# A change to a kernel

A Trainium2 kernel in raw Bass. Each change is traced through the code before it is run; then its result is given, and at the end why.

## The inputs

From the reference program:

~~~python
D_MODEL = 2048
BATCH = 1
SEQ = 256
DEPTH = 1
GRID_W = 64
CTX_LEN = 256
MIX_WIDTH = D_MODEL
ATT_WIDTH = MIX_WIDTH // 2
RWKV_WIDTH = MIX_WIDTH - ATT_WIDTH
ATT_HEAD_DIM = 128
N_Q_HEADS = ATT_WIDTH // ATT_HEAD_DIM
N_KV_HEADS = 2
GQA_GROUP = N_Q_HEADS // N_KV_HEADS
KV_WIDTH = N_KV_HEADS * ATT_HEAD_DIM
WINDOW = 128
BLOCK = 128
ROPE_BASE = 10000.0
RWKV_HEAD_DIM = 64
N_RWKV_HEADS = RWKV_WIDTH // RWKV_HEAD_DIM
LORA_W = 64
LORA_A = 64
LORA_G = 128
N_DIR = 2
ATT_IN = ATT_WIDTH + 2 * KV_WIDTH
RWKV_IN = 3 * RWKV_WIDTH + N_DIR * (LORA_W + LORA_A) + LORA_G
IN_WIDTH = ATT_IN + RWKV_IN
D_FF = 4 * D_MODEL
N_MOD = 6
NORM_EPS = 1e-6
GN_EPS = 64e-5
kernel_name = 'hybrid_swa_rwkv7_diffusion_block'
_drawn_inputs = setup_inputs
def setup_inputs(seed: int = 0) -> dict:
    key = jax.random.key(seed)
    ks = jax.random.split(key, 32)
    L, D, R = DEPTH, D_MODEL, RWKV_WIDTH
    f32 = jnp.float32
    def nrm(k, shape, scale):
        return jax.random.normal(k, shape, f32) * scale
    def gain(k, shape):
        return 1.0 + nrm(k, shape, 0.02)
    return {
        'x': nrm(ks[0], (BATCH, SEQ, D), 1.0),
        'c': nrm(ks[1], (BATCH, D), 1.0),
        'ctx': nrm(ks[2], (BATCH, CTX_LEN, D), 1.0),
        'c_ctx': nrm(ks[3], (D,), 1.0),
        'w_ada': nrm(ks[4], (L, D, N_MOD * D), D ** -0.5),
        'b_ada': nrm(ks[5], (L, N_MOD * D), 0.01),
        'g_pre_mix': gain(ks[6], (L, D)),
        'g_post_mix': gain(ks[7], (L, D)),
        'g_pre_mlp': gain(ks[8], (L, D)),
        'g_post_mlp': gain(ks[9], (L, D)),
        'w_in': nrm(ks[10], (L, D, IN_WIDTH), D ** -0.5),
        'attn_sink': nrm(ks[11], (L, N_Q_HEADS), 0.5),
        'rwkv_mu_prev': jax.random.uniform(ks[12], (L, RWKV_IN), f32, 0.0, 0.5),
        'rwkv_mu_next': jax.random.uniform(ks[13], (L, RWKV_IN), f32, 0.0, 0.5),
        'rwkv_w0': nrm(ks[14], (L, N_DIR, R), 0.5),
        'rwkv_w2': nrm(ks[15], (L, N_DIR, LORA_W, R), 0.5 * LORA_W ** -0.5),
        'rwkv_a0': nrm(ks[16], (L, N_DIR, R), 0.5),
        'rwkv_a2': nrm(ks[17], (L, N_DIR, LORA_A, R), 0.5 * LORA_A ** -0.5),
        'rwkv_g2': nrm(ks[18], (L, LORA_G, R), LORA_G ** -0.5),
        'rwkv_k_k': 0.85 + nrm(ks[19], (L, R), 0.05),
        'rwkv_k_a': 1.0 + nrm(ks[20], (L, R), 0.05),
        'rwkv_r_k': nrm(ks[21], (L, N_RWKV_HEADS, RWKV_HEAD_DIM), 0.1),
        'rwkv_ln_w': gain(ks[22], (L, R)),
        'rwkv_ln_b': nrm(ks[23], (L, R), 0.01),
        'w_out': nrm(ks[24], (L, D, D), D ** -0.5),
        'w_mlp_in': nrm(ks[25], (L, D, D_FF), D ** -0.5),
        'w_mlp_out': nrm(ks[26], (L, D_FF, D), D_FF ** -0.5),
    }
def setup_inputs(seed=0):
    import zlib
    import numpy as np
    out = dict(_drawn_inputs(seed))
    spreads = {}
    factors = {'b_ada': 3.135,
     'g_pre_mix': 3.761,
     'g_post_mix': 4.946,
     'g_pre_mlp': 19.216,
     'g_post_mlp': 60.556,
     'attn_sink': 8.0,
     'rwkv_ln_w': 113.61,
     'rwkv_ln_b': 200.0,
     'rwkv_k_k': 4.992}
    for name, (base, spread) in spreads.items():
        noise = np.random.default_rng([zlib.crc32(name.encode()), seed]).standard_normal(out[name].shape)
        drawn = base * np.exp(spread * noise) if base else spread * noise
        out[name] = jnp.asarray(drawn.astype(out[name].dtype))
    for name, factor in factors.items():
        out[name] = (out[name] * factor).astype(out[name].dtype)
    return out
~~~

## The kernel

This version passes the check below. Parts that the changes do not touch are left out, as marked.

~~~python
from contextlib import ExitStack
import numpy as np
import concourse.bass as bass
from concourse import mybir
F32 = mybir.dt.float32
F32R = mybir.dt.float32r
ALU = mybir.AluOpType
ACT = mybir.ActivationFunctionType
AX = mybir.AxisListType
P = 128
D = 2048
KT = D // P
SEQ, CTX = 256, 256
TOK = CTX + SEQ
NQ, NKV, HD = 8, 2, 128
GQ = NQ // NKV
# ... lines 17 to 21 left out
L = 64
NCH = TOK // L
HC = NCH // 2
# ... lines 25 to 75 left out
        self.eng, self.sem, self.base, self.n = eng, sem, 0, 0
# ... lines 77 to 87 left out
def build_program(nc, x, c, ctx_tok, c_ctx, w_ada, b_ada, g_pre_mix, g_post_mix, g_pre_mlp, g_post_mlp,
# ... lines 89 to 91 left out
    with stack:
        sem = lambda name: stack.enter_context(nc.semaphore(name))
        PS = [stack.enter_context(nc.psum_tensor(f"bank{b}", [P, 512], F32)) for b in range(8)]
# ... lines 95 to 192 left out
        zz = [ga.place(f"zz{d}", [P, NCH, P]) for d in range(2)]
        assert ga.at >= ta.at
        bda = [ga.place(f"bda{d}", [P, NCH, P]) for d in range(2)]
        bdk = [ga.place(f"bdk{d}", [P, NCH, P]) for d in range(2)]
        bdb = [ga.place(f"bdb{d}", [P, NCH, P]) for d in range(2)]
        aak = [ga.place(f"aak{d}", [P, NCH, P]) for d in range(2)]
# ... lines 199 to 202 left out
        vt = gh.place("vt", [P, NCH, P])
# ... lines 204 to 218 left out
        S_ = [gh.place(f"S{d}", [P, P]) for d in range(2)]
        U_ = [gh.place(f"U{d}", [P, P]) for d in range(2)]
        P_ = [gh.place(f"P{d}", [P, P]) for d in range(2)]
# ... lines 222 to 255 left out
        e_zero, e_bias, e_acc, e_red, e_gt = (sem("gate_zeroed"), sem("gate_bias_landed"), sem("gate_block_added"),
                                              sem("gate_partitions_summed"), sem("gate2_ready"))
        prm_T, prm_done = sem("params_transposed"), sem("params_in_columns")
        silu_sig, silu_done = sem("silu_sigmoid"), sem("silu_ready")
        row_out, row_T, mod_done = sem("mod_row_out"), sem("mod_transposed"), sem("mod_in_columns")
        ss_done, sq_done, xhat_done = sem("squares_summed"), sem("root_done"), sem("tokens_normed")
        xT_done, hm_done, hh_done, hl_done = sem("tokens_transposed"), sem("modulated"), sem("h_high"), sem("h_low")
        whi_ready, wlo_ready, w_used = sem("weights_high"), sem("weights_low"), sem("weights_used")
        ctx_out, rot_out = sem("context_kv_out"), sem("latent_qkv_out")
        kT_done, kT_out = sem("k_transposed"), sem("kT_out")
        slab_base, slab_done = sem("slab_base"), sem("slab_shifted")
        dve_s, act_s, pool_s = sem("vector_chain"), sem("scalar_chain"), sem("gpsimd_chain")
        a_qh, a_qT, a_qTo, a_sc, a_lg = sem("q_head_copied"), sem("q_transposed"), sem("qT_out"), sem("scores_done"), sem("negmax_ready")
        a_ex, a_pr, a_pT, a_pTo, a_o, a_oo = sem("exps_done"), sem("probs_ready"), sem("probs_transposed"), sem("pT_out"), sem("att_product"), sem("att_out")
        g_w, g_pc, g_kq, g_nr, g_rt, g_kk = sem("lora_landed"), sem("tile_params"), sem("k_squares"), sem("k_norms"), sem("k_roots"), sem("kk_ready")
        g_lo, g_sg, g_cum, g_ex, g_gg = sem("lora_products"), sem("sigmoids"), sem("decay_sums"), sem("decay_exps"), sem("gate_out")
        g_sa, g_bb, g_bd, g_ba = sem("rates_by_k"), sem("block_b_ready"), sem("operands_ready"), sem("block_a_ready")
        g_vb, g_am, g_ae, g_tr, g_to = sem("v_blocks"), sem("chunk_products"), sem("chunk_masked"), sem("tilde_transposed"), sem("tilde_out")
# ... lines 274 to 280 stand in the diff
        r_yb, r_bo, r_gg, r_mu, r_sq, r_bm, r_var, r_vt, r_sd, ft_done = (
            sem("y_out"), sem("bonus_ready"), sem("gate_kept"), sem("y_means"), sem("y_squares"), sem("means_read"),
            sem("y_variances"), sem("y_var_eps"), sem("y_roots"), sem("tile_done"))
        ft_init = sem("zero_blocks")
        t_lora = sem("lora_inputs")
        d_mh, d_ml = sem("mix_high"), sem("mix_low")
        hl_pool = sem("h_low_odd")
        d_out, d_ss, d_rt, d_xh = sem("out_evacuated"), sem("out_squares"), sem("out_roots"), sem("x1_normed")
        d_gp, d_dg, d_gm, d_gt, d_x, d_x1 = sem("gpost_landed"), sem("gate_diag"), sem("gate_rows"), sem("gate_ready"), sem("x_again"), sem("x1_ready")
        d_tr, d_hm, d_hh, d_hl = sem("x1_transposed"), sem("x1_modulated"), sem("h2_high"), sem("h2_low")
        e_re, e_ff = sem("mlp_relu"), sem("mlp_squared")
        f_fh, f_fl = sem("ff_high"), sem("ff_low")
        o_out, o_ss, o_rt, o_fin, o_st = (sem("mlp_evacuated"), sem("mlp_squares"), sem("mlp_root"), sem("result_ready"),
                                          sem("result_stored"))
        a_rc = sem("sums_inverted")
        pe_go, pool_go = sem("tensor_goes_on"), sem("gpsimd_goes_on")
        x_var, r_yc = sem("token_variances"), sem("y_centred")
        def chunk(d, n):
            return n if d == 0 else HC * (n // HC) + HC - 1 - n % HC
        DVE_LINKS = 21
        LBANK = (4, 6, 0, 1)
# ... lines 302 to 364 left out
        def _(pool):
# ... lines 366 to 391 left out
            for t in (*bda, *bdk, *bdb, vbd):
# ... lines 393 to 413 left out
            def turn(i, prep):
                if prep:
# ... lines 416 to 418 left out
                for d in range(2):
                    pool.wait_ge(g_bd, 2 * i + d + 1)
                    for h, hs in enumerate(halves):
                        copy(bda[d][hs, :, hs], ar[d][hs, :, 0:L], g_ba, 6 * i + 3 * d + h + 1)
                    copy(rch[d][:, :, :], ar[d][:, HC:NCH, L:P], g_ba, 6 * i + 3 * d + 3)
                if prep:
# ... lines 425 to 447 left out
        def _(act):
# ... lines 449 to 478 left out
            for b in range(8):
                A(modrow[:, b * 512:(b + 1) * 512], PS[b][0:2, :], ACT.Copy).then_inc(row_out, 1)
            for kt in range(KT):
# ... lines 482 to 484 left out
                A(hth[:, kt, :], hmod[:, kt % 4, :], ACT.Copy).then_inc(hh_done, 1)
            def high(m, i=0, n=SLOT):
# ... lines 487 to 493 left out
                A(whi[s][:, 0:n], raw[s][:, 0:n], ACT.Copy).then_inc(whi_ready, 1)
# ... lines 495 to 501 left out
            for t in range(2):
                A(ktk[:, t, :], PS[t][:, 0:256], ACT.Copy).then_inc(ctx_out, 1)
                A(vtk[:, t, :], PS[t][:, 256:512], ACT.Copy).then_inc(ctx_out, 1)
            def base(q, i, dst, mu, last=False):
                if not last:
# ... lines 507 to 511 left out
                A(dst, PS[q % 2][:, 0:n], ACT.Copy, scale=mu).then_inc(slab_base, 1)
# ... lines 513 to 524 left out
            for j in range(2):
                e = 2 * (turns - 1) + j
                base(q0 + j + 2 * (turns - 1), 0, s_kv[:, e, :], mu0[:, T_K + e:T_K + e + 1], last=j == 1)
            act.wait_ge(m_acc, M_GROUPS * KT)
            for g in range(NKV):
                act.wait_ge(kT_done, g + 1)
                A(ktr[:, g, :], PS[g][:, :], ACT.Copy).then_inc(kT_out, 1)
            act.wait_ge(s_sink, 16)
            def queries_out(h):
                act.wait_ge(a_qT, h + 2)
                A(qT[:, :, :].rearrange("p a n -> p (a n)"), PS[2][:, 0:256], ACT.Copy, scale=float(HD) ** -0.5).then_inc(a_qTo, 1)
# ... lines 536 to 541 left out
            def head(h, j, ahead=3):
                for t in range(2):
                    act.wait_ge(a_pT, 2 * h + t + 1)
                    A(pT[:, t, :], PS[5 + t][:, :], ACT.Copy).then_inc(a_pTo, 1)
# ... lines 546 to 550 left out
                A(mixt[:, bass.ds(h, 1), :].rearrange("p a n -> p (a n)"), PS[7][:, 0:SEQ], ACT.Copy).then_inc(a_oo, 1)
# ... lines 552 to 562 left out
            def prep_square(t):
                act.wait_ge(g_pc, t + 1)
                if not fresh(t):
                    act.wait_ge(g_cum, 2 * t)
                A(sgt[0][:, :], s_kv[:, bass.ds(t, 1), :].rearrange("p a n -> p (a n)"), ACT.Square, scale=pc[:, C_KK:C_KK + 1]).then_inc(g_kq, 1)
            def prep_root(t):
                act.wait_ge(g_nr, t + 1)
                if not fresh(t):
                    act.wait_ge(g_kb, 2 * t)
                A(kd[0][:, :], PS[2][:, :], ACT.Sqrt).then_inc(g_rt, 1)
            def prep_sigmoid(t, k):
                act.wait_ge(g_lo, 5 * t + k + 1)
                if k == 2 and not fresh(t):
                    act.wait_ge(g_bb, 4 * t)
                A((sgt, sat)[k // 2][k % 2][:, :], PS[(5, 7, 2, 5)[k]][:, :], ACT.Sigmoid, bias=pc[:, C_W0 + k:C_W0 + k + 1]).then_inc(g_sg, 1)
            def prep_exp(t, d):
                act.wait_ge(g_cum, 2 * t + d + 1)
                if not fresh(t):
                    act.wait_ge(g_el, 2 * t)
                o = 1 - d
                A(ep[d][:, :, o:o + L], cum[d][:, :].rearrange("p (c t) -> p c t", t=L), ACT.Exp, scale=-DECAY).then_inc(g_ex, 1)
                act.wait_ge(g_ex, 4 * t + 2 * d + 1)
                A(cum[d][:, :], cum[d][:, :], ACT.Exp, scale=DECAY).then_inc(g_ex, 1)
            def prep_gate(t):
                act.wait_ge(g_lo, 5 * t + 5)
# ... lines 588 to 595 stand in the diff
                    act.wait_ge(c_so, 2 * (NCH - 1) * i)
                act.wait_ge(g_ex, 4 * i + 4)
                for d in range(2):
                    A(elast[d][:, :], ep[d][:, :, L if d == 0 else 0], ACT.Copy).then_inc(g_el, 1)
                for q, (d, k, g) in enumerate(TURNED):
                    act.wait_ge(g_tr, 10 * i + q + 1)
                    A((bkt, bbt)[k][d][:, HC * g:HC * g + HC, :], PS[4 + q % 2 * 2][:, :], ACT.Copy).then_inc(g_to, 1)
# ... lines 603 to 614 stand in the diff
                act.wait_ge(g_el, 2 * i + 2)
                for n in range(NCH):
                    for d in range(2):
# ... lines 618 to 624 stand in the diff
                            A(Se[d][:, :], S_[d][:, :], ACT.Copy, scale=elast[d][:, ck:ck + 1]).then_inc(c_se, 1)
                    if read and n == 1:
                        read_square(i - 1)
                    if read and n == 3:
                        read_root(i - 1)
                    if n == 5:
                        move(i)
            def move(i):
                if not fresh(i):
                    act.wait_ge(ft_done, i)
                act.wait_ge(r_bo, i + 1)
                act.wait_ge(r_gg, i + 1)
                A(yb[:, 1, :], bonus[:, :], ACT.Copy).then_inc(r_mv, 1)
                A(gg[:, :], ggh[:, :], ACT.Copy).then_inc(r_mv, 1)
            def read_square(r):
                act.wait_ge(r_yc, r + 1)
                A(yq[:, 0, :], yb[:, 0, :], ACT.Square).then_inc(r_sq, 1)
            def read_root(r):
                act.wait_ge(r_vt, r + 1)
                A(yq[:, 0, :], yq[:, 1, :], ACT.Sqrt).then_inc(r_sd, 1)
            prep_square(0)
            for n in range(NCH):
                for step in PREP.get(n, ()):
# ... lines 648 to 652 left out
            def mix_high(t):
                A(h2h[:, 4 * t:4 * t + 4, :], mixt[:, 4 * t:4 * t + 4, :], ACT.Copy).then_inc(d_mh, 1)
# ... lines 655 to 687 left out
            for kt in range(KT):
                act.wait_ge(d_hm, kt + 1)
                A(h2h[:, kt, :], hm2[:, kt % 4, :], ACT.Copy).then_inc(d_hh, 1)
# ... lines 691 to 698 left out
            def hidden(i, j):
                act.wait_ge(w_used, 2 * i + (M_MO + j - 1))
                A(fsh[j][:, :], ffh[:, bass.ds(2 * i + j, 1), :].rearrange("p a n -> p (a n)"), ACT.Copy).then_inc(f_fh, 1)
# ... lines 702 to 718 left out
        def _(dve):
            ch = Chain(dve, dve_s)
            TT, TS, STT = nc.vector.tensor_tensor, nc.vector.tensor_scalar, nc.vector.scalar_tensor_tensor
# ... lines 722 to 820 left out
            def shift(q, i, dst, tile, last=False, between=lambda: None):
                if not last:
# ... lines 823 to 855 left out
            for j in range(2):
                e = 2 * (turns - 1) + j
                shift(q0 + e, 0, s_kv[:, e, :], T_K + e, last=j == 1, between=lambda: mods(turns - 1, j))
# ... lines 859 to 900 left out
            def prep_params(t):
                if not fresh(t):
                    dve.wait_ge(g_sg, 4 * t)
                nc.vector.tensor_copy(pc[:, 0:9], prm[:, P_FT:P_FT + 9 * FT].rearrange("p (v f) -> p v f", f=FT)[:, :, bass.ds(t, 1)]
                                      .rearrange("p v a -> p (v a)")).then_inc(g_pc, 1)
                dve.wait_ge(g_pc, t + 1)
                ch.link(TS(pc[:, 9:10], pc[:, C_KA:C_KA + 1], -1.0, 1.0, ALU.mult, ALU.add))
            def prep_inverse_norms(t):
# ... lines 909 to 911 left out
            def prep_unit_keys(t):
                STT(out=kk[:, :], in0=keys_of(t), scalar=pc[:, C_KK:C_KK + 1], in1=kd[0][:, :], op0=ALU.mult, op1=ALU.mult).then_inc(g_kk, 1)
                dve.wait_ge(g_kk, t + 1)
            def prep_sums(t, d):
                dve.wait_ge(g_sg, 4 * t + d + 1)
                if not fresh(t):
                    dve.wait_ge(g_bb, 4 * t)
                step = 1 if d == 0 else -1
                nc.vector.tensor_tensor_scan(cum[d][:, ::step], rst[d][:, ::step], sgt[d][:, ::step], 0.0, ALU.mult, ALU.add
                                             ).then_inc(g_cum, 1)
            def prep_rates(t, d):
                dve.wait_ge(g_sg, 4 * t + d + 3)
                ch.link(TS(kd[d][:, :], sat[d][:, :], pc[:, C_KA:C_KA + 1], pc[:, 9:10], ALU.mult, ALU.add))
                TT(sat[d][:, :], sat[d][:, :], kk[:, :], ALU.mult).then_inc(g_sa, 1)
                ch.link(TT(kd[d][:, :], kd[d][:, :], keys_of(t), ALU.mult))
            def prep_key_blocks(t, d):
                dve.wait_ge(g_ex, 4 * t + 2 * d + 2)
                if not fresh(t):
                    dve.wait_ge(g_tm, 4 * LEVELS * t)
                for hs in halves:
                    last = TT(bdk[d][hs, :, hs], c3(kd[d][hs, :]), c3(cum[d][hs, :]), ALU.mult)
                last.then_inc(g_kb, 1)
                if d == 1:
                    ch.link(TT(kb[:, :], kd[0][:, CTX:TOK], kd[1][:, CTX:TOK], ALU.add))
            def prep_reads(t, d):
                dve.wait_ge(g_ex, 4 * t + 2 * d + 1)
                if not fresh(t):
                    dve.wait_ge(g_ba, 6 * t)
                TT(ar[d][:, HC:NCH, L:P], c3(flat(s_r, t)), ep[d][:, HC:NCH, 1 - d:1 - d + L], ALU.mult)
# ... lines 941 to 949 stand in the diff
            wide = lambda b: PS[b][:, :].rearrange("p (c n) -> p c n", n=P)
            def bd(dst, src, d, cs):
                m = strict[d].rearrange("p (h t) -> p h t", h=2).unsqueeze(1).to_broadcast([P, HC, 2, L])
                return TT(dst[d][:, cs, :].rearrange("p c (h t) -> p c h t", h=2),
                          src.unsqueeze(2).to_broadcast([P, HC, 2, L]), m, ALU.mult)
            context = lambda d, k: PS[PAIR[d][0]][:, k * SEQ:(k + 1) * SEQ].rearrange("p (c n) -> p c n", n=L)
            def masked_start(t, d):
                if not fresh(t):
                    dve.wait_ge(g_tm, 4 * LEVELS * t)
                    dve.wait_ge(g_ze, 4 * LEVELS * t)
                for cs, src, k in ((low_, context(d, 0), 1), (high_, wide(PAIR[d][1])[:, :, 0:L], 2)):
                    dve.wait_ge(g_am, 6 * t + 3 * d + k)
                    ch.link(bd(dd, src, d, cs))
                    ch.link(TT(zn[d][:, cs, :], dd[d][:, cs, :], per(lv1[d]), ALU.mult))
# ... lines 964 to 970 stand in the diff
            def read_y(r):
                dve.wait_ge(c_yd, 8 * r + 8)
                nc.vector.tensor_copy(yb[:, 0, :], PS[6][:, 0:SEQ]).then_inc(r_yb, 1)
                ch.link(nc.vector.tensor_copy(pcr[:, :], prm[:, P_FT:P_FT + 9 * FT].rearrange("p (v f) -> p v f", f=FT)
                                              [:, C_LNW:C_LNB + 1, bass.ds(r, 1)].rearrange("p v a -> p (v a)")))
            def read_centre(r):
                dve.wait_ge(r_mu, r + 1)
                STT(out=yb[:, 0, :], in0=PS[5][:, 0:SEQ], scalar=-1.0 / L, in1=yb[:, 0, :], op0=ALU.mult, op1=ALU.add).then_inc(r_yc, 1)
                STT(out=yb[:, 1, :], in0=PS[5][:, SEQ:TOK], scalar=0.5, in1=flat(s_kv, r + FT)[:, CTX:TOK], op0=ALU.mult, op1=ALU.mult
                    ).then_inc(r_bm, 1)
            def read_variance(r):
                dve.wait_ge(r_var, r + 1)
                TS(yq[:, 1, :], PS[2][:, 0:SEQ], 1.0 / L, GN_EPS, ALU.mult, ALU.add).then_inc(r_vt, 1)
            def read_mix(r):
                dve.wait_ge(r_sd, r + 1)
                ch.link(nc.vector.reciprocal(yq[:, 1, :], yq[:, 0, :]))
                ch.link(TT(yb[:, 0, :], yb[:, 0, :], yq[:, 1, :], ALU.mult))
                ch.link(TS(yb[:, 0, :], yb[:, 0, :], pcr[:, 0:1], pcr[:, 1:2], ALU.mult, ALU.add))
                ch.link(TT(yb[:, 0, :], yb[:, 0, :], yb[:, 1, :], ALU.add))
                TT(flat(mixt, r + NQ), yb[:, 0, :], gg[:, :], ALU.mult).then_inc(ft_done, 1)
                dve.wait_ge(ft_done, r + 1)
            def keep_bonus(i):
                dve.wait_ge(g_gg, i + 1)
                if not fresh(i):
                    dve.wait_ge(r_mv, 2 * i)
                STT(out=bonus[:, :], in0=flat(s_r, i), scalar=pc[:, C_RK:C_RK + 1], in1=kb[:, :], op0=ALU.mult, op1=ALU.mult).then_inc(r_bo, 1)
                nc.vector.tensor_copy(ggh[:, :], ggn[:, :]).then_inc(r_gg, 1)
                dve.wait_ge(r_gg, i + 1)
                dve.wait_ge(r_bo, i + 1)
            def turn(i, read, prep):
# ... lines 1001 to 1028 stand in the diff
                            dve.wait_ge(c_s, 2 * (NCH - 1) * i + 2 * n + d + 1)
                            e = elast[d][:, ck:ck + 1]
                            if n == 0:
                                dve.wait_ge(g_el, 2 * i + d + 1)
                                TS(S_[d][:, :], PS[3 * d][:, 0:P], e, None, ALU.mult).then_inc(c_so, 1)
                            else:
# ... lines 1035 to 1042 stand in the diff
                        read_variance(i - 1)
                    if read and n == 4:
                        read_mix(i - 1)
                    if prep and n == NCH - 1:
                        masked_start(i + 1, 0)
            prep_params(0)
# ... lines 1049 to 1054 stand in the diff
            turn(0, False, True)
            with dve.Fori(1, FT - 1) as i:
                ch.enter(i, DVE_LINKS, 1)
                turn(i, True, True)
            ch.leave(FT - 2)
            turn(FT - 1, True, False)
            read_y(FT - 1)
            ch.link(nc.vector.memset(ones[:, :], 1.0))
            for b in range(4):
                TT(diag[:, 4 * b:4 * b + 4, :], ident.unsqueeze(1).to_broadcast([P, 4, P]),
                   modc[:, M_GT1 + 4 * b:M_GT1 + 4 * b + 4, 0:1].to_broadcast([P, 4, P]), ALU.mult).then_inc(d_dg, 1)
                if b == 1:
                    read_centre(FT - 1)
            read_variance(FT - 1)
            def mix_low(t):
                dve.wait_ge(d_mh, t + 1)
                TT(h2l[:, 4 * t:4 * t + 4, :], mixt[:, 4 * t:4 * t + 4, :], h2h[:, 4 * t:4 * t + 4, :].bitcast(F32),
                   ALU.subtract).then_inc(d_ml, 1)
            dve.wait_ge(r_bm, FT)
# ... lines 1074 to 1095 left out
            for t in range(2):
                for b in range(4):
                    part = slice(b * 512, b * 512 + 512)
                    last = STT(out=mm_[:, t, part], in0=PS[4 * t + b][:, :], scalar=stat[:, 18 + t:19 + t], in1=gates[:, 0, part],
                               op0=ALU.mult, op1=ALU.mult)
                ch.link(last)
# ... lines 1102 to 1156 left out
            for t in range(2):
                for b in range(4):
                    part = slice(b * 512, b * 512 + 512)
                    last = STT(out=ffo[:, t, part], in0=PS[4 * t + b][:, :], scalar=stat[:, 18 + t:19 + t], in1=gates[:, 1, part],
                               op0=ALU.mult, op1=ALU.mult)
                ch.link(last)
                TT(fin[:, t, :], ffo[:, t, :], x1[:, t, :], ALU.add).then_inc(o_fin, 1)
        @block.tensor
        def _(pe):
            mm, tr = nc.tensor.matmul, nc.tensor.transpose
# ... lines 1167 to 1175 left out
            def ada_rows(i, slots, first=False, final=False):
                for k in slots:
                    pe.wait_ge(ada_landed[k], 16 * i + 16)
                    for b in range(3):
                        last = mm(PS[4 * (k % 2) + b][0:2, :], silc[:, 2 * i + k // 2, :], ada[k][:, b * 512:(b + 1) * 512], start=first and k < 2, stop=final and k >= 2)
                    last.then_inc(ada_used, 1)
# ... lines 1182 to 1185 left out
            for h in range(2):
                for j in range(2):
                    last = mm(PS[4 * h + 3][0:2, :], pick[:, j, :], aacc[:, h, j, :], start=j == 0, stop=j == 1)
                last.then_inc(ada_sum, 1)
# ... lines 1190 to 1205 left out
            for kt in range(KT):
# ... lines 1207 to 1210 left out
                for bank, t, w in groups:
                    ts = slice(t * P, (t + 1) * P)
                    for n, (a_, b_) in enumerate(parts(hth[:, kt, ts], htl[:, kt, ts], s, w)):
                        last = mm(bank[:, :], a_, b_, start=kt == 0 and n == 0, stop=kt == KT - 1 and n == 2)
                last.then_inc(w_used, 1)
            def slab_tile(q, i, tok):
# ... lines 1217 to 1224 left out
                for kt in range(KT):
                    w = slice(kt * P, (kt + 1) * P)
                    for k, (a_, b_) in enumerate(parts(hth[:, kt, tok], htl[:, kt, tok], s, w)):
                        last = mm(PS[q % 2][:, 0:n], b_, a_, start=kt == 0 and k == 0, stop=kt == KT - 1 and k == 2)
                last.then_inc(w_used, 1)
# ... lines 1230 to 1236 left out
            def mod_sum(acc, k0):
                for k in range(4):
                    last = mm(PS[2][:, k0 + k:k0 + k + 1], acc[:, k * P:(k + 1) * P], onec[:, :], start=True, stop=True)
                return last
            pe.wait_ge(rot_out, 1)
            pe.wait_ge(m_acc, KT * (M_EARLY + 1))
            for g in range(M_EARLY):
                last = mod_sum(macc[g], 4 * g)
            last.then_inc(m_red, 1)
# ... lines 1246 to 1270 left out
            def scores(h):
# ... lines 1272 to 1274 left out
                for t in range(2):
                    mm(PS[(3, 0)[h % 2] + t][:, :], qT[:, t, :], ktr[:, h // GQ, :], start=True, stop=True).then_inc(a_sc, 1)
# ... lines 1277 to 1280 left out
            for h in range(NQ):
# ... lines 1282 to 1291 left out
                for t in range(2):
                    pe.wait_ge(a_pTo, 2 * h + t + 1)
                    for k in range(4):
                        last = mm(PS[7][:, t * P:(t + 1) * P], vtk[:, k, h // GQ * HD:(h // GQ + 1) * HD], pT[:, t, k * P:(k + 1) * P],
                                  start=k == 0, stop=k == 3)
                last.then_inc(a_o, 1)
            pe.wait_ge(t_lora, 2)
            pe.wait_ge(a_oo, NQ + 1)
            def prep_norms(t):
                pe.wait_ge(g_kq, t + 1)
                mm(PS[2][:, :], ones_bd, sgt[0][:, :], start=True, stop=True).then_inc(g_nr, 1)
            def prep_lora(t, k):
                if k == 0:
                    pe.wait_ge(g_w, 48 * t + 48)
                if k == 2:
                    pe.wait_ge(g_rt, t + 1)
                if k > 2:
                    pe.wait_ge(g_sg, 4 * t + k - 2)
                if k < 4:
                    src, hs = (s_w, s_a)[k // 2], halves[k % 2]
                    ins = mm(PS[(5, 7, 2, 5)[k]][:, :], wsl[hs, k // 2, :], src[hs, :], start=True, stop=True)
                else:
                    ins = mm(PS[7][:, 0:SEQ], wsl[:, 2, :], s_g[:, :], start=True, stop=True)
                ins.then_inc(g_lo, 1)
            PAIR = [(2, 5, 7), (0, 1, 3)]
            def pair_products(t, d):
                pe.wait_ge(g_bb, 4 * t + 2 * d + 2)
                pe.wait_ge(g_kb, 2 * t + d + 1)
                pe.wait_ge(g_bd, 2 * t + d + 1)
                if d == 0:
                    pe.wait_ge(g_sg, 4 * t + 4)
                    pe.wait_ge(g_gg, t + 1)
                for k, lhs in enumerate((bdb[d], bdk[d])):
                    for c_ in range(HC):
                        last = mm(PS[PAIR[d][0]][:, k * SEQ + c_ * L:k * SEQ + (c_ + 1) * L], lhs[:, c_, :], ar[d][:, c_, 0:L],
                                  start=True, stop=True)
                last.then_inc(g_am, 1)
                for k, lhs in enumerate((bdb[d], bdk[d])):
                    for c_ in range(HC):
# ... lines 1331 to 1338 stand in the diff
                mm(PS[5][:, :], ones_bd, yb[:, :, :].rearrange("p a n -> p (a n)"), start=True, stop=True).then_inc(r_mu, 1)
            def read_variances(r):
                pe.wait_ge(r_sq, r + 1)
                pe.wait_ge(r_bm, r + 1)
                mm(PS[2][:, 0:SEQ], ones_bd, yq[:, 0, :], start=True, stop=True).then_inc(r_var, 1)
            def y_known(n, d):
                c_ = chunk(d, n) - HC
                y = PS[6][:, c_ * L:(c_ + 1) * L]
                mm(y, S_[d][:, :], rch[d][:, c_, :], start=n == HC and d == 0, stop=False)
                mm(y, vt[:, HC + c_, :], ark[d][:, c_, :], start=False, stop=False)
            def y_last(n, d):
                c_ = chunk(d, n) - HC
                mm(PS[6][:, c_ * L:(c_ + 1) * L], U_[d][:, :], arb[d][:, c_, :], start=False,
                   stop=n == NCH - 1 and d == 1).then_inc(c_yd, 1)
            def turn(i, read, prep):
                pair_products(i, 1)
                if read:
                    pe.wait_ge(r_yb, i)
                for q, (d, k, g) in enumerate(TURNED):
                    if q >= 2:
                        pe.wait_ge(g_to, 10 * i + q - 1)
                    for c_ in range(HC):
                        t_ = tr(PS[4 + q % 2 * 2][:, c_ * P:(c_ + 1) * P], (bdk, bdb)[k][d][:, HC * g + c_, :], ident)
                    t_.then_inc(g_tr, 1)
                pe.wait_ge(g_vb, 2 * i + 2)
                for g in range(2):
                    pe.wait_ge(g_to, 10 * i + 7 + g)
                    for c_ in range(HC):
                        t_ = tr(PS[4 + 2 * g][:, c_ * P:(c_ + 1) * P], vbd[:, HC * g + c_, :], ident)
                    t_.then_inc(g_tr, 1)
                def turn_x(z, s, d, g):
                    for k in range(HC):
                        t_ = tr(PS[LBANK[s]][:, k * P:(k + 1) * P], z[d][:, HC * g + k, :], ident)
                    t_.then_inc(g_xt, 1)
                for s, (d, g) in enumerate(STREAMS):
# ... lines 1374 to 1380 stand in the diff
                    n = 4 * LEVELS * i + 4 * l
                    for s, (d, g) in enumerate(STREAMS):
                        pe.wait_ge(g_xo, n + s + 1)
                        for k in range(HC):
# ... lines 1385 to 1390 stand in the diff
                    for s, (d, g) in enumerate(STREAMS):
                        pe.wait_ge(g_te, n + s + 1)
                        for k in range(HC):
                            ck = HC * g + k
                            last = mm(PS[LBANK[s]][:, k * P:(k + 1) * P], bdb[d][:, ck, :], (zz if l else zn)[d][:, ck, :], start=True, stop=True)
                        last.then_inc(g_zm, 1)
                    if l < LEVELS - 1:
                        for s, (d, g) in enumerate(STREAMS):
                            pe.wait_ge(g_ze, n + s + 1)
# ... lines 1400 to 1412 stand in the diff
                        read_variances(i - 1)
                    if prep and n == 5:
                        if read:
                            pe.wait_ge(r_vt, i)
                        pair_products(i + 1, 0)
# ... lines 1418 to 1424 stand in the diff
                            mm(PS[3 * d][:, 0:P], bkt[d][:, ck, :], vt[:, ck, :], start=True, stop=False)
                    if n >= HC:
                        for d in range(2):
                            y_known(n, d)
                    for d in range(2):
# ... lines 1430 to 1435 stand in the diff
            for l in range(LEVELS):
                for step in PREP.get(l, ()):
                    step(0)
            pair_products(0, 0)
            turn(0, False, True)
            with pe.Fori(1, FT - 1) as i:
                turn(i, True, True)
            turn(FT - 1, True, False)
            read_means(FT - 1)
            for b in range(4):
                pe.wait_ge(d_dg, b + 1)
                mm(PS[(0, 1, 3, 4)[b]][:, :], ones[:, :], diag[:, 4 * b:4 * b + 4, :].rearrange("p k n -> p (k n)"),
                   start=True, stop=True).then_inc(d_gm, 1)
                if b == 2:
                    read_variances(FT - 1)
            pe.wait_ge(d_gt, 4)
            pe.wait_ge(r_vt, FT)
            for kt in range(KT):
# ... lines 1454 to 1458 left out
                for b in range(8):
                    ts = slice(b // 4 * P, (b // 4 + 1) * P)
                    w = slice(b % 4 * 512, b % 4 * 512 + 512)
                    for n, (a_, b_) in enumerate(parts(h2h[:, kt, ts], h2l[:, kt, ts], s, w)):
                        last = mm(PS[b][:, :], a_, b_, start=kt == 0 and n == 0, stop=kt == KT - 1 and n == 2)
                last.then_inc(w_used, 1)
            pe.wait_ge(d_x1, 2)
            pe.wait_ge(d_xh, 2)
            for kt in range(KT):
                if kt >= 4:
                    pe.wait_ge(d_hm, kt - 3)
                for t in range(2):
                    t_ = mm(PS[kt % 4][:, t * P:(t + 1) * P], x1[:, t, kt * P:(kt + 1) * P], dg2[:, t, :], start=True, stop=True)
                t_.then_inc(d_tr, 1)
            pe.wait_ge(d_hl, KT)
            for cb in range(4):
                with pe.Fori(0, KT // 2) as i:
                    for j in range(2):
# ... lines 1477 to 1480 left out
                        for kt in range(KT):
                            for k, (a_, b_) in enumerate(parts(h2h[:, kt, :], h2l[:, kt, :], s, slice(kt * P, (kt + 1) * P))):
                                last = mm(PS[j][:, 0:SEQ], b_, a_, start=kt == 0 and k == 0, stop=kt == KT - 1 and k == 2)
                        last.then_inc(w_used, 1)
                pe.wait_ge(e_acc, KT * (cb + 1) + 4)
                mm(PS[2 + cb][:, :], ones[:, :], gates[:, 1, cb * 512:(cb + 1) * 512], start=True, stop=True).then_inc(e_red, 1)
            pe.wait_ge(e_re, F_FF + 2)
            pe.wait_ge(e_gt, 4)
            def mlp_out(i, j, first=False, final=False):
# ... lines 1490 to 1493 left out
                for b in range(8):
                    ts = slice(b // 4 * P, (b // 4 + 1) * P)
                    w = slice(b % 4 * 512, b % 4 * 512 + 512)
                    for n, (a_, b_) in enumerate(parts(fsh[j][:, ts], fsl[j][:, ts], s, w)):
                        last = mm(PS[b][:, :], a_, b_, start=first and n == 0, stop=final and n == 2)
                last.then_inc(w_used, 1)
# ... lines 1500 to 1525 left out
~~~

## The check

Each version is built for the chip and then run in the instruction-level simulator with its race detector on. The run must end, and the outputs must be finite and agree with the reference within bounds. A version can fail by a data race, a semaphore race, a deadlock, NaN or inf, wrong values, a read of memory that it has not written, or a refusal by the build. The simulator fills memory that was never written with NaN and refuses most reads of bytes that still belong to an earlier tile.

## Change 1, to the kernel above

~~~diff
--- before.py
+++ after.py
@@ -274,7 +274,7 @@
         g_z1, g_xt, g_xo, g_tm, g_te, g_zm, g_ze = (sem("z_started"), sem("x_transposed"), sem("x_out"), sem("t_product"),
                                                     sem("t_masked"), sem("z_product"), sem("z_added"))
         c_se = sem("state_decayed")
-        g_kb, r_mv = sem("key_blocks_ready"), sem("bonus_and_gate_moved")
+        g_kb, r_mv, g_aa = sem("key_blocks_ready"), sem("bonus_and_gate_moved"), sem("rates_bank_masked")
         g_el, c_p, c_po, c_u, c_uo, c_s, c_so = (sem("last_decays"), sem("p_product"), sem("p_out"), sem("u_product"),
                                                  sem("u_out"), sem("state_product"), sem("state_out"))
         c_yd = sem("y_added")
@@ -588,8 +588,8 @@
                 if not fresh(t):
                     act.wait_ge(r_gg, t)
                 A(ggn[:, :], PS[7][:, 0:SEQ], ACT.Copy).then_inc(g_gg, 1)
-            PREP = {0: [prep_root, lambda t: prep_sigmoid(t, 0)], 1: [lambda t: prep_sigmoid(t, 1), lambda t: prep_sigmoid(t, 2)],
-                    2: [lambda t: prep_sigmoid(t, 3), lambda t: prep_exp(t, 0)], 3: [lambda t: prep_exp(t, 1), prep_gate]}
+            PREP = {1: [prep_root, lambda t: prep_sigmoid(t, 0)], 2: [lambda t: prep_sigmoid(t, 1), lambda t: prep_sigmoid(t, 2)],
+                    3: [lambda t: prep_sigmoid(t, 3), lambda t: prep_exp(t, 0)], 4: [lambda t: prep_exp(t, 1), prep_gate]}
             def turn(i, read, prep):
                 if not fresh(i):
                     act.wait_ge(c_yd, 8 * i)
@@ -603,12 +603,12 @@
                 for g in range(2):
                     act.wait_ge(g_tr, 10 * i + 9 + g)
                     A(vt[:, HC * g:HC * g + HC, :], PS[4 + 2 * g][:, :], ACT.Copy).then_inc(g_to, 1)
-                if prep:
-                    prep_square(i + 1)
                 for l in range(LEVELS):
                     for s, (d, g) in enumerate(STREAMS):
                         act.wait_ge(g_xt, 4 * LEVELS * i + 4 * l + s + 1)
                         A(bdk[d][:, HC * g:HC * g + HC, :], PS[LBANK[s]][:, :], ACT.Copy).then_inc(g_xo, 1)
+                    if prep and l == 0:
+                        prep_square(i + 1)
                     if prep:
                         for step in PREP.get(l, ()):
                             step(i + 1)
@@ -618,7 +618,7 @@
                         act.wait_ge(c_p, 2 * NCH * i + 2 * n + d + 1)
                         if n:
                             act.wait_ge(c_so, 2 * (NCH - 1) * i + 2 * n + d - 1)
-                        A(P_[d][:, :], PS[3 * d][:, 0:P], ACT.Copy).then_inc(c_po, 1)
+                        A(P_[d][:, :], PS[3 * d + 1][:, 0:P], ACT.Copy).then_inc(c_po, 1)
                     if 0 < n < NCH - 1:
                         for d in range(2):
                             ck = chunk(d, n)
@@ -941,9 +941,9 @@
                 STT(out=ar[d][:, :, 0:L], in0=c3(kk[:, :]), scalar=-1.0, in1=ep[d][:, :, d:d + L],
                     op0=ALU.mult, op1=ALU.mult).then_inc(g_bd, 1)
                 dve.wait_ge(g_bd, 2 * t + d + 1)
-            PREP = {0: [prep_inverse_norms], 1: [prep_unit_keys, lambda t: prep_sums(t, 0)],
-                    2: [lambda t: prep_sums(t, 1), lambda t: prep_rates(t, 0)],
-                    3: [lambda t: prep_rates(t, 1), lambda t: prep_reads(t, 0)], 4: [lambda t: prep_reads(t, 1)]}
+            PREP = {1: [prep_inverse_norms], 2: [prep_unit_keys, lambda t: prep_sums(t, 0)],
+                    3: [lambda t: prep_sums(t, 1), lambda t: prep_rates(t, 0)],
+                    4: [lambda t: prep_rates(t, 1), lambda t: prep_reads(t, 0)]}
             PAIR = [(2, 5, 7), (0, 1, 3)]
             low_, high_ = slice(0, HC), slice(HC, NCH)
             per = lambda m: m.unsqueeze(1).to_broadcast([P, HC, m.free_size()])
@@ -964,7 +964,10 @@
                     TT(zn[d][:, cs, :], zn[d][:, cs, :], per(ident), ALU.add).then_inc(g_z1, 1)
             def masked_rest(t, d):
                 TT(arb[d][:, :, :], wide(PAIR[d][1])[:, :, L:P], per(incl[d]), ALU.mult)
-                bd(aak, context(d, 1), d, low_)
+                last = bd(aak, context(d, 1), d, low_)
+                if d == 1:
+                    last.then_inc(g_aa, 1)
+            def masked_keys(t, d):
                 dve.wait_ge(g_am, 6 * t + 3 * d + 3)
                 bd(aak, wide(PAIR[d][2])[:, :, 0:L], d, high_)
                 TT(ark[d][:, :, :], wide(PAIR[d][2])[:, :, L:P], per(incl[d]), ALU.mult).then_inc(g_ae, 1)
@@ -1001,28 +1004,32 @@
                 if read:
                     read_y(i - 1)
                 masked_start(i, 1)
-                for d in range(2):
-                    masked_rest(i, d)
-                keep_bonus(i)
-                if prep:
-                    prep_params(i + 1)
+                masked_rest(i, 1)
                 for l in range(LEVELS):
                     for s, (d, g) in enumerate(STREAMS):
                         dve.wait_ge(g_tm, 4 * LEVELS * i + 4 * l + s + 1)
                         TT(bdb[d][:, HC * g:HC * g + HC, :], PS[LBANK[s]][:, :].rearrange("p (c n) -> p c n", n=P),
                            per(lvt[d][l]), ALU.mult).then_inc(g_te, 1)
+                    if l == 0:
+                        keep_bonus(i)
+                        if prep:
+                            prep_params(i + 1)
+                        masked_rest(i, 0)
                     for s, (d, g) in enumerate(STREAMS):
                         cs = slice(HC * g, HC * g + HC)
                         dve.wait_ge(g_zm, 4 * LEVELS * i + 4 * l + s + 1)
                         TT(zz[d][:, cs, :], (zz if l else zn)[d][:, cs, :], PS[LBANK[s]][:, :].rearrange("p (c n) -> p c n", n=P), ALU.add
                            ).then_inc(g_ze, 1)
+                    if l == 0:
+                        masked_keys(i, 0)
+                        masked_keys(i, 1)
                     if prep:
                         for step in PREP.get(l, ()):
                             step(i + 1)
                 for n in range(NCH):
                     for d in range(2):
                         dve.wait_ge(c_u, 2 * NCH * i + 2 * n + d + 1)
-                        nc.vector.tensor_copy(U_[d][:, :], PS[3 * d + 1][:, 0:P]).then_inc(c_uo, 1)
+                        nc.vector.tensor_copy(U_[d][:, :], PS[3 * d + 1][:, P:2 * P]).then_inc(c_uo, 1)
                     if n < NCH - 1:
                         for d in range(2):
                             ck = chunk(d, n)
@@ -1035,8 +1042,11 @@
                                 dve.wait_ge(c_se, 2 * (NCH - 2) * i + 2 * n + d - 1)
                                 STT(out=S_[d][:, :], in0=PS[3 * d][:, 0:P], scalar=e, in1=Se[d][:, :], op0=ALU.mult, op1=ALU.add
                                     ).then_inc(c_so, 1)
-                    if prep and n in (0, 3):
-                        prep_key_blocks(i + 1, n // 3)
+                    if prep and n == 0:
+                        prep_key_blocks(i + 1, 0)
+                    if prep and n == 3:
+                        prep_reads(i + 1, 1)
+                        prep_key_blocks(i + 1, 1)
                     if read and n == 1:
                         read_centre(i - 1)
                     if read and n == 2:
@@ -1049,6 +1059,7 @@
             for l in range(LEVELS):
                 for step in PREP.get(l, ()):
                     step(0)
+            prep_reads(0, 1)
             for d in range(2):
                 prep_key_blocks(0, d)
             masked_start(0, 0)
@@ -1331,8 +1342,8 @@
                         last = mm(PS[PAIR[d][1 + k]][:, c_ * P:(c_ + 1) * P], lhs[:, HC + c_, :], ar[d][:, HC + c_, :],
                                   start=True, stop=True)
                     last.then_inc(g_am, 1)
-            PREP = {0: [prep_norms, lambda t: prep_lora(t, 0)], 1: [lambda t: prep_lora(t, 1), lambda t: prep_lora(t, 2)],
-                    2: [lambda t: prep_lora(t, 3), lambda t: prep_lora(t, 4)]}
+            PREP = {1: [prep_norms, lambda t: prep_lora(t, 0)], 2: [lambda t: prep_lora(t, 1), lambda t: prep_lora(t, 2)],
+                    3: [lambda t: prep_lora(t, 3), lambda t: prep_lora(t, 4)]}
             def read_means(r):
                 pe.wait_ge(r_yb, r + 1)
                 pe.wait_ge(r_mv, 2 * r + 2)
@@ -1374,7 +1385,7 @@
                     if s < 2:
                         pe.wait_ge(g_to, 10 * i + 9 + s)
                     if s == 2:
-                        pe.wait_ge(g_ae, 2 * i + 2)
+                        pe.wait_ge(g_aa, i + 1)
                     pe.wait_ge(g_z1, 4 * i + s + 1)
                     turn_x(zn, s, d, g)
                 for l in range(LEVELS):
@@ -1385,6 +1396,8 @@
                             ck = HC * g + k
                             last = mm(PS[LBANK[s]][:, k * P:(k + 1) * P], dd[d][:, ck, :], bdk[d][:, ck, :], start=True, stop=True)
                         last.then_inc(g_tm, 1)
+                    if l == 1:
+                        pe.wait_ge(g_ae, 2 * i + 2)
                     if prep:
                         for step in PREP.get(l, ()):
                             step(i + 1)
@@ -1400,13 +1413,17 @@
                             turn_x(zz, s, d, g)
                 pe.wait_ge(g_ze, 4 * LEVELS * i + 4 * LEVELS)
                 pe.wait_ge(g_ba, 6 * i + 6)
+                def known_p(n, d):
+                    ck = chunk(d, n)
+                    return mm(PS[3 * d + 1][:, 0:P], aak[d][:, ck, :], vt[:, ck, :], start=True, stop=n == 0)
                 for n in range(NCH):
                     for d in range(2):
                         ck = chunk(d, n)
                         if n:
                             pe.wait_ge(c_so, 2 * (NCH - 1) * i + 2 * n + d - 1)
-                            mm(PS[3 * d][:, 0:P], bda[d][:, ck, :], S_[d][:, :], start=True, stop=False)
-                        mm(PS[3 * d][:, 0:P], aak[d][:, ck, :], vt[:, ck, :], start=n == 0, stop=True).then_inc(c_p, 1)
+                            mm(PS[3 * d + 1][:, 0:P], bda[d][:, ck, :], S_[d][:, :], start=False, stop=True).then_inc(c_p, 1)
+                        else:
+                            known_p(n, d).then_inc(c_p, 1)
                     if read and n == 0:
                         read_means(i - 1)
                     if read and n == 2:
@@ -1418,7 +1435,7 @@
                     for d in range(2):
                         ck = chunk(d, n)
                         pe.wait_ge(c_po, 2 * NCH * i + 2 * n + d + 1)
-                        mm(PS[3 * d + 1][:, 0:P], zz[d][:, ck, :], P_[d][:, :], start=True, stop=True).then_inc(c_u, 1)
+                        mm(PS[3 * d + 1][:, P:2 * P], zz[d][:, ck, :], P_[d][:, :], start=True, stop=True).then_inc(c_u, 1)
                     if n < NCH - 1:
                         for d in range(2):
                             ck = chunk(d, n)
@@ -1430,6 +1447,7 @@
                         pe.wait_ge(c_uo, 2 * NCH * i + 2 * n + d + 1)
                         if n < NCH - 1:
                             mm(PS[3 * d][:, 0:P], bbt[d][:, chunk(d, n), :], U_[d][:, :], start=False, stop=True).then_inc(c_s, 1)
+                            known_p(n + 1, d)
                     if n >= HC:
                         for d in range(2):
                             y_last(n, d)
~~~

### Trace

1. The hunks in order.
 - A new semaphore `g_aa` is added.
 - ACT `PREP` keys move up by one (1..4).
 - `prep_square` moves behind the level-0 `g_xo` copies.
 - The ACT copy of P reads `PS[3*d+1][:, 0:P]`.
 - DVE `PREP` keys move up by one, and `prep_reads(t, 1)` leaves the table.
 - `masked_rest` is split, with `g_aa` on d=1 and a new `masked_keys` that carries `g_ae`.
 - In the DVE turn, `masked_rest(i, 0)`, `keep_bonus` and `prep_params` go into level 0 and `masked_keys` ends it. U is read from columns P:2P. `prep_reads(i+1, 1)` sits at n=3.
 - The DVE prologue gains `prep_reads(0, 1)`.
 - PE `PREP` keys move up by one.
 - Stream 2 waits on `g_aa`, and `g_ae` is waited at l=1.
 - P goes to bank 3d+1, the aak product goes first through `known_p`, and U goes to columns P:2P. `known_p(n+1, d)` follows the state product.

2. LEVELS stands in left-out lines. The old DVE table had key 4 and the prologue runs `range(LEVELS)`. The old `prep_reads(t, 1)` had to run, because `g_bd` is waited to 2t+2, so LEVELS is at least 5. The new keys up to 4 all run.

3. Can level-0 products overwrite pair products not yet read? `pair_products(i, 1)` fills banks 0, 1 and 3. LBANK is (4, 6, 0, 1). Stream 2 waits `g_aa >= i+1`. That increment sits on the read of bank 0 columns 256:512, and the arb read of bank 1 stands before it on DVE. The Trainium skill's PSUM page says VectorE's queue is strict FIFO. `masked_start(i, 1)` reads are covered by `g_z1` and the same order. Bank 3 is read in `masked_keys(i, 1)`, and its next writer is the state product, after `g_ae`. Banks 0 and 1 are free when rewritten.

4. Banks 2, 5 and 7 hold d=0 products. `masked_rest(i, 0)` reads 2 and 5, and `masked_keys(i, 0)` reads 7. PE preparation writes them from level 1, after `pe.wait_ge(g_ae, 2 * i + 2)`. Counts: `masked_keys` d=0 gives 2i+1 and d=1 gives 2i+2. For i=0 the wait is 2, for i=7 it is 16. The last turn has no preparation but still waits, so aak and ark are complete before the chain.

5. Does that wait make a cycle? DVE reaches `masked_keys` after level-0 `g_zm`. PE issued those products before level 1. They need `g_te`, which DVE gives before `keep_bonus`. `keep_bonus` needs `g_gg` and `r_mv` 2i, both from the previous turn or the prologue. `prep_params` needs `g_sg` 4(i+1), also past. ACT `prep_square` waits `g_pc`, after all four `g_xo` of level 0. No cycle.

6. The preparation by levels, t=i+1:
 - Level 1: PE norms and lora 0; ACT root and sigmoid 0; DVE inverse norms.
 - Level 2: lora 1 and 2 (k=2 needs `g_rt`, level 1); sigmoids 1 and 2; DVE unit keys and `prep_sums(0)` (needs `g_sg` 4t+1).
 - Level 3: lora 3 and 4 (need 4t+1 and 4t+2); sigmoid 3 and `prep_exp(0)` (needs `g_cum` 2t+1, level 2); DVE sums 1 and rates 0 (4t+3).
 - Level 4: `prep_exp(1)` needs `g_cum` 2t+2, level 3; DVE rates 1 needs 4t+4, level 3; reads 0 needs `g_ex` 4t+1.
 Every wait points to the same or an earlier level. In each level ACT copies its `g_xo` before its steps, so PE always gets through. The prologue keeps the same order, apart from nothing but the explicit reads of d=1.

7. A shifted order: `read_means(i-1)` at n=0 writes bank 5, which sigmoid 3 of tile i+1 reads. Previously DVE waited for `g_sg` 4t+4 at level 3, ahead of the last `g_ze`. Now that wait comes after the last `g_ze`. Is the read still ordered? Sigmoid 3 is issued on ACT at level 3, ahead of the level-4 `g_xo` copies, and PE waits for those before its level-4 products. ScalarE is strict FIFO too, so the bank read has ended. Bank 2 at n=2 is held by `r_sq`, raised by ACT later than sigmoid 2. Bank 7 is held by `g_gg` t+1 in `pair_products`.

8. `prep_reads(i+1, 1)` at n=3 reads kk and ep[1] and writes ar[1]. kk next changes at the following level 2, later on DVE. ep[1] is rewritten by `prep_exp`, which waits for a `g_cum` that DVE raises after these reads. ar[1] of the previous tile: the pool's copies are held by `g_ba` 6t, and PE's reads precede `g_am`, which `masked_keys` waited for. `g_bd` still rises d=0 then d=1, and PE at n=5 needs only 2t+1. The pool takes 2t+2 in the next turn. The waits with which the pool protects bda and rch are in left-out lines; `g_bd` arrives only later than before.

9. The chain with numbers, d=0: P in bank 1 columns 0:128, U in bank 1 columns 128:256, S in bank 0. For d=1: banks 4, 4 and 3. At n=0 `known_p` has start and stop and raises `c_p`. It follows the last `g_ze`, so banks 1 and 4 are read out. `c_po` is waited before U is written, so ACT's read of that bank is over. `c_uo` is waited before `known_p(1, d)`, so DVE's read of U is over.

10. The PSUM page of the Trainium skill states that `first_mm` clears the bits of the whole bank in the written quadrants, not the data. Could U's start spoil P's open sum? The order in bank 1 is U(n) start, `known_p(n+1)` start, then bda at n+1 with `start=False`, then U(n+1). Nothing starts in that bank between `known_p` and bda: `y_last` uses bank 6, and d=1 uses bank 4. The bits for columns 0:128 are set, so bda adds. The sum is the same two terms.

11. `c_p` counts: two at n=0 from `known_p`, two at each n of 1..7 from bda; the tail `known_p` raises nothing. That makes 16, the 2·NCH of the waits. S(n) in bank 3d starts after `c_so` of n-1, as the P step waited for it. For n=7 there is no tail `known_p`. The next turn's `pair_products(i+1, 1)` into 0, 1 and 3 follows the last `c_so`, `c_po` and `c_uo`.

12. P_[d] is rewritten on `c_p(n)`, which follows U(n-1) on PE, and matmuls complete in program order. aak is overwritten next turn after `read_y` waited for `c_yd`. `DVE_LINKS` stays 21: each function with links still runs as often per turn as before, and `masked_rest` had none. Operands keep their shapes, each DVE instruction reads at most one PSUM tensor, and one more semaphore is small.

13. Forecast: no fault is found. The riskiest new access is `known_p(n+1, d)`, opening a sum in the bank that U just occupied; `pe.wait_ge(c_uo, 2 * NCH * i + 2 * n + d + 1)` closes it. What stays open is the pool's left-out waits.

Verdict before the run: it passes the check (chance of passing: 84 in 100).

### Result

The version passed the check.

## Why change 1 passed

A near version deadlocked:

~~~text
DeadlockException: Deadlock detected!
simulate(): machine quiescent with 46 timeline(s) still parked — deadlock:
  core 0 I-1540: parked on SemWait { wait: SyncWait { sync_type: semaphore, id: 165, ant_name: Some("tile_params"), wait_mode: sem_ge_imm, wait_value: Some(2), wait_reg: None }, receive_overhead_ns: 4 }
  core 0 I-331: parked on SemWait { wait: SyncWait { sync_type: semaphore, id: 202, ant_name: Some("y_added"), wait_mode: sem_ge_imm, wait_value: Some(64), wait_reg: None }, receive_overhead_ns: 0 }
[cut]
~~~

From that version to this one:

~~~diff
--- before.py
+++ after.py
@@ -604,10 +604,10 @@
                     act.wait_ge(g_tr, 10 * i + 9 + g)
                     A(vt[:, HC * g:HC * g + HC, :], PS[4 + 2 * g][:, :], ACT.Copy).then_inc(g_to, 1)
-                if prep:
-                    prep_square(i + 1)
                 for l in range(LEVELS):
                     for s, (d, g) in enumerate(STREAMS):
                         act.wait_ge(g_xt, 4 * LEVELS * i + 4 * l + s + 1)
                         A(bdk[d][:, HC * g:HC * g + HC, :], PS[LBANK[s]][:, :], ACT.Copy).then_inc(g_xo, 1)
+                    if prep and l == 0:
+                        prep_square(i + 1)
                     if prep:
                         for step in PREP.get(l, ()):
~~~

The place most easily broken is where `prep_params(i + 1)` moved. DVE now issues it only after the four level-0 waits on `g_tm`. PE raises those counts only after `pe.wait_ge(g_xo, n + s + 1)`, and ACT raises `g_xo` with its level-0 copies into `bdk`.

The near version kept `prep_square(i + 1)` ahead of those copies. It waits `act.wait_ge(g_pc, t + 1)`, so ACT waits for DVE, DVE for PE, and PE for ACT. In turn 0, t is 1 and the value is 2, which is exactly the message's parked wait on `tile_params`. The message does not print the rest of the cycle; the code gives it. The wait on `y_added` for 64 is likely a consequence: 8 increments per turn over 8 turns.

Here `if prep and l == 0: prep_square(i + 1)` stands after all four copies, so PE and DVE advance and `g_pc` arrives. In the kernel before the change, the early `prep_square` was safe because DVE ran `prep_params(i + 1)` before its level loop. The deciding rule is from the code: no engine may wait on a count whose producer needs a later instruction of that same engine.

The trace in hindsight. The forecast was right. Step 5 decided it: it put ACT's wait on `g_pc` after all four `g_xo` of level 0 and found no cycle. Step 13 ranked `known_p(n+1, d)` as the riskiest access, while the near run points at the place closed in step 5. Step 7's order against the last `g_ze` rests on LEVELS being 5, and that value is left out; its closure through the level-4 `g_xo` does not need it. Step 8 left the pool's waits open; the pass settles them for the simulator only, and a chip was not run.

To carry over. When a step that raises a semaphore moves behind a new wait inside a cross-engine loop, follow every wait on that semaphore and check that its engine has already issued what the new wait needs.
